# A change to a kernel

A Trainium2 kernel in raw Bass. Each change is traced through the code before it is run; then its result is given, and at the end why.

## The inputs

From the reference program:

~~~python
D_MODEL = 1024
BATCH = 1
SEQ = 512
DEPTH = 2
MIX_WIDTH = D_MODEL
MLA_WIDTH = D_MODEL // 2
SGU_WIDTH = D_MODEL // 4
POOL_WIDTH = D_MODEL // 4
MLA_HEADS = 4
V_HEAD = MLA_WIDTH // MLA_HEADS
QK_NOPE = 64
QK_ROPE = 32
QK_HEAD = QK_NOPE + QK_ROPE
Q_LORA = D_MODEL // 4
KV_LORA = D_MODEL // 8
ROPE_THETA = 10000.0
Q_BLOCK = 128
SGU_HEADS = 4
SGU_HEAD_DIM = SGU_WIDTH // SGU_HEADS
CHUNK = 128
POOL_WINDOWS = (2, 4, 8, 16)
POOL_GROUPS = len(POOL_WINDOWS)
POOL_GROUP_DIM = POOL_WIDTH // POOL_GROUPS
IN_WIDTH = Q_LORA + KV_LORA + QK_ROPE + 2 * SGU_WIDTH + POOL_WIDTH
FFN_HIDDEN = -(-8 * D_MODEL // (3 * 256)) * 256
EPS = 1e-6
HG_HEADS = 4
HG_HEAD_DIM = 128
HG_DIM = HG_HEADS * HG_HEAD_DIM
GLA_HEADS = 4
GLA_DK = 64
GLA_DV = 128
GLA_KDIM = GLA_HEADS * GLA_DK
GLA_VDIM = GLA_HEADS * GLA_DV
GLA_RANK = 16
GLA_TAU = 16.0
LA_CHUNK = 64
NSA_HEADS = 8
NSA_KV_GROUPS = 2
NSA_REP = NSA_HEADS // NSA_KV_GROUPS
NSA_DH = 64
NSA_DIM = NSA_HEADS * NSA_DH
SLC_BLK = 64
def setup_inputs(seed=0):
    out = dict(first_inputs(seed))
    for name, value in second_inputs(seed + 1).items():
        if name != "x":
            out[name + "_2"] = value
    return out
def setup_inputs(seed=0):
    import zlib
    import numpy as np
    out = dict(_drawn_inputs(seed))
    spreads = {}
    factors = {'g_mix_norm': 3.57,
     'g_q_lat': 8.0,
     'g_kv_lat': 4.229,
     'g_q_head': 7.56,
     'g_k_head': 8.0,
     'g_sgu_v': 26.944,
     'b_spatial': 8.0,
     'g_out_mla': 6.026,
     'g_out_sgu': 8.0,
     'g_out_pool': 8.0,
     'g_ffn_norm': 6.457,
     'norm1_g_2': 4.216,
     'hg_lb_2': 8.0,
     'hg_norm_g_2': 44.994,
     'gla_b_2': 4.319,
     'gla_norm_g_2': 43.733,
     'cmp_pos_k_2': 157.688,
     'cmp_pos_v_2': 123.098,
     'cmp_w1_k_2': 10.016,
     'cmp_w2_k_2': 9.751,
     'norm2_g_2': 19.251,
     'final_norm_g_2': 25.788,
     'cmp_w1_v_2': 2.724}
    for name, (base, spread) in spreads.items():
        noise = np.random.default_rng([zlib.crc32(name.encode()), seed]).standard_normal(out[name].shape)
        drawn = base * np.exp(spread * noise) if base else spread * noise
        out[name] = __import__('jax').numpy.asarray(drawn.astype(out[name].dtype))
    for name, factor in factors.items():
        out[name] = (out[name] * factor).astype(out[name].dtype)
    return out
~~~

## The kernel

This version passes the check below. Parts that the changes do not touch are left out, as marked.

~~~python
import math
from contextlib import ExitStack
import numpy as np
import concourse.bass as bass
from concourse import mybir
F32 = mybir.dt.float32
F32R = mybir.dt.float32r
I32 = mybir.dt.int32
U32 = mybir.dt.uint32
ACT = mybir.ActivationFunctionType
ALU = mybir.AluOpType
AX_X = mybir.AxisListType.X
P = 128
T = 512
NT = T // P
D = 1024
ND = D // P
# ... lines 18 to 33 left out
def columns(spec):
    out, at = {}, 0
    for name, n in spec:
        out[name] = slice(at, at + n)
        at += n
    return out, at
CONST, NCONST = columns([
    ("ident", P), ("levels", 7 * P), ("ones", P), ("negdiag", P), ("rot2", P), ("rot1", P), ("ind", 12), ("causalT", P),
    ("cos2", T), ("sin2", T), ("negcmp", NT * NCMP), ("invcount", 32), ("invwin", 2),
    ("invfreq", 1), ("eps", 1), ("eps96", 1), ("validcmp", NT), ("lb", 8)])
COLUMNS = slice(CONST["invcount"].start, NCONST)
# ... lines 45 to 51 stand in the diff
NPAR = max(NPAR1, NPAR2)
class Signal:
    def __init__(self, sem, per, start=0):
        self.sem, self.per, self.start = sem, per, start
    def __call__(self, n, k):
        return self.sem, n * self.per + (self.start + k)
def build(nc, xT, pos, wstream, params, const, outT):
    ctx = ExitStack()
    with ctx:
        def sb(name, shape, dt=F32):
            return ctx.enter_context(nc.sbuf_tensor(name, shape, dt))
        def signal(name, per, start=0):
            return Signal(ctx.enter_context(nc.semaphore(name)), per, start)
# ... lines 65 to 69 left out
        par = sb("par", [P, NPAR])
# ... lines 71 to 90 left out
        bank = [ctx.enter_context(nc.psum_tensor(f"bank{i}", [P, T], F32)) for i in range(8)]
# ... lines 92 to 95 left out
        sg_std, sg_rstd = tok[:, 96:100], tok[:, 100:104]
# ... lines 97 to 101 left out
        def C(name, rows=slice(0, P)):
            return cst[rows, CONST[name]]
        def view(off, *dims):
            n = int(np.prod(dims))
            assert off + n <= MIX, (off, dims)
            a = arena[:, off:off + n]
            if len(dims) == 1:
                return a
            if len(dims) == 2:
                return a.rearrange("p (a b) -> p a b", a=dims[0])
            return a.rearrange("p (a b c) -> p a b c", a=dims[0], b=dims[1])
# ... lines 113 to 119 stand in the diff
            ("v", 13312, (NT, 256)), ("win_b", 14336, (T + 16,)), ("kvlat", 17424, (T,)), ("sqkr", 17936, (T,)),
            ("sqlat", W0, (3, T)), ("hsq", 20384, (5, T)), ("pin", 23968, (2, T + 16)),
            ("win_a", 25024, (T + 16,)), ("ta", 23968, (T,)), ("tb", 24480, (T,))]}
        aprobT = [view(14864 + 1280 * e, 1280) for e in range(2)]
        m1["cos"], m1["sin"] = rope1[:, 0, :], rope1[:, 1, :]
        low_part = arena[:, MIX + GAP:MIX + GAP + ND * T].rearrange("p (a b) -> p a b", a=ND)
        qx, kx, rope_t, amask, mixsq = low_part[:, 0:3], low_part[:, 3:6], low_part[:, 6], low_part[:, 7], low_part
        mix = h
        m2 = {}
        at = 0
# ... lines 130 to 141 left out
        nprob = [[view((W0, W0 + 2560, 2048)[i] + 1280 * e, 1280) for e in range(2)] for i in range(3)]
# ... lines 143 to 174 left out
        def rest_bank(j):
            return bank[(0, 1, 5, 0, 2, 4, 7, 2)[j]]
# ... lines 177 to 241 left out
        wo_r = signal("w_out_input_ready", ND)
# ... lines 243 to 267 left out
        sg_rs = signal("sgu_rstd", 1)
        sg_w = signal("sgu_weights_masked", 4)
        sg_v = signal("sgu_values_normed", NT)
        sg_mm = signal("sgu_mixed", 2)
        sg_z = signal("sgu_biased", 2)
# ... lines 273 to 277 left out
        pl_o = signal("pool_out", 2)
        mx_sq = signal("mix_squares", 4)
# ... lines 280 to 286 stand in the diff
        mx_n = signal("mix_normed", 4)
        wo_mm = signal("w_out_product", ND)
        at_z = signal("attention_mask_laid", 2)
        at_s = signal("attention_pair_scores", 8)
        at_m = signal("attention_pair_masked", 8)
# ... lines 292 to 299 stand in the diff
        ns_m = later(at_m, 32)
        ns_e = later(at_e, 32)
        ns_w = later(at_w, 16)
        ns_c = later(at_c, 8)
        ns_t = later(at_t, 64)
        ns_o = later(at_o, 64)
        ns_v = later(at_v, 8)
# ... lines 307 to 395 left out
        def diag4(s):
            off = W0 + 2048 * s
# ... lines 398 to 448 left out
        def _(sp):
# ... lines 450 to 452 left out
            def params_in(n):
                sp.dma_start(par[:, :], params[bass.ds(n, 1)].rearrange("a p n -> p (a n)")).then_inc(s_par.sem, 16)
# ... lines 455 to 505 left out
        def _(pe):
            def product(out, lhsT, rhs, start=True, stop=True):
                return pe.matmul(out, lhsT, rhs, start=start, stop=stop)
            ALL = slice(0, P)
            def token_sums(b, parts):
                for m in range(NT):
                    for i, (a, rows) in enumerate(parts):
                        last = product(b[:, m:m + 1], a[rows, m * P:m * P + P], C("ones", rows)[:, 0:1],
                                       i == 0, i == len(parts) - 1)
                return last
# ... lines 516 to 519 left out
            def norm_sum(n, parts):
                token_sums(bank[6], [(usq[:, j, :], ALL) for j in parts]).then_inc(n_ss.sem, 1)
# ... lines 522 to 555 left out
            def w_out(nf, l, split, hi, lo, order):
                for j in range(ND):
                    pe.wait_ge(*split(l, j + 1))
                    for n, k in enumerate(order):
                        if j == 0:
                            pe.wait_ge(*wo_r(nf, n + 1))
                        last = halves_product(out_bank(j)[:, :], j % 2, k, hi[k], lo[k], n == 0, n == ND - 1)
                    last.then_inc(wo_mm.sem, 1)
            def ffn(nf, norm_pass, nsq):
                def gate_up(g, r, it):
                    for w, (banks, used) in enumerate(((bank[0:3], gate_s), (bank[3:6], act_ready))):
# ... lines 567 to 577 left out
                        if first:
                            pe.wait_ge(*n_ac(norm_pass, ND - 2))
                            pe.wait_ge(*n_sq(norm_pass, ND))
                            token_sums(bank[7], [(nsq[:, 0, :], ALL), (nsq[:, ND - 1, :], ALL)]).then_inc(n_ss.sem, 1)
# ... lines 582 to 625 left out
            def mixer1(l):
# ... lines 627 to 629 left out
                def dense(g, s, blocks=range(ND)):
                    if 0 in blocks:
                        pe.wait_ge(*w1_split(l, s + 1 if g else 0))
                        z_wait(g)
                    for k in blocks:
                        if g == 0 and k == ND // 2:
                            pe.wait_ge(*w1_split(l, 1))
                        if g == 0:
                            pe.wait_ge(*u_ready(l, k + 1))
                        last = block_product(z_bank(g)[:, :], weights1(s), k, u_hi[k], u_lo[k], k == 0, k == ND - 1)
                    if ND - 1 in blocks:
                        last.then_inc(z_mm.sem, 1)
                def values(part):
                    pe.wait_ge(*w1_split(l, 5 + part))
                    if part == 0:
                        pe.wait_ge(*z_out(l, 3))
                    outs = [bank[1 + m // 2][:, (m % 2) * 256:(m % 2) * 256 + 256] for m in range(NT)]
                    token_tile(weights1(4 + part), range(4 * part, 4 * part + 4), 256, outs).then_inc(z_mm.sem, 1)
                def lat_sum(i):
                    blocks = ((0, 1), (2,))[i]
                    pe.wait_ge(*z_sq(l, blocks[-1] + 1))
                    token_sums(bank[3 + i], [(m1["sqlat"][:, c, :], ALL) for c in blocks]).then_inc(lat_ss.sem, 1)
                def lat_spread(i):
                    pe.wait_ge(*lat_rc(l, i + 1))
                    spread(bank[3 + i], four(lat_rstd, i)).then_inc(lat_rs.sem, 1)
                def head_sum(i):
                    pe.wait_ge(*hd_sq(l, (3, 5)[i]))
                    parts = ((0, 0), (1, 1), (2, 2)) if i == 0 else ((3, 0), (4, 1))
                    for m in range(NT):
                        for n, (c, ind) in enumerate(parts):
                            last = product(bank[6][:, 4 * m:4 * m + 4], m1["hsq"][:, c, m * P:m * P + P],
                                           C("ind")[:, 4 * ind:4 * ind + 4], n == 0, n == len(parts) - 1)
                    last.then_inc(hd_ss.sem, 1)
                def rotate(i):
                    pe.wait_ge(*hd_n(l, 3 * i + 3))
                    product(bank[(5, 3)[i]][:, :], C("rot1"), (qx, kx)[i][:, 2, :]).then_inc(hd_rot.sem, 1)
                dense(0, 0)
                dense(1, 1)
                dense(2, 2)
                pe.wait_ge(s_const, 16)
# ... lines 670 to 683 stand in the diff
                pe.wait_ge(*lat_n(l, 2))
                for i in range(3):
                    z_wait(6 + i)
                    for c in range(2):
                        at = c * 384 + i * P
                        last = product(bank[(6 + i) % 3][:, :], ring[:, 6 % RING, at:at + P], m1["qlat"][:, c, :],
# ... lines 690 to 723 left out
                dense(17, 8)
                def score_pair(w):
                    for t in range(NT):
# ... lines 727 to 733 left out
                            product(outs[e], qx[rows, w, t * P:t * P + P], kx[rows, w, 0:n], True, False)
                        for e in range(2):
# ... lines 736 to 768 stand in the diff
                pe.wait_ge(*hd_r(l, 2))
                pe.wait_ge(*pl_r(l, 2))
                def gated(b):
                    for hh in range(2):
                        hd = 2 * b + hh
                        for m in range(NT):
                            last = product(bank[4 + b][64 * hh:64 * hh + 64, m * P:m * P + P],
                                           m1["v"][:, m, hd * 64:hd * 64 + 64],
                                           par[:, PAR1["w_sp"]][:, hd * P:hd * P + P])
# ... lines 778 to 781 left out
                turn_pair(0, 0)
                pe.wait_ge(*at_m(l, 7))
                pe.wait_ge(*sg_v(l, NT))
                pe.wait_ge(*sg_w(l, 4))
                gated(0)
# ... lines 787 to 793 stand in the diff
                dense(18, 9, (0, 1))
# ... lines 795 to 807 stand in the diff
                pe.wait_ge(*sg_z(l, 2))
                mix_sum(0)
# ... lines 810 to 818 stand in the diff
                        last = block_product(b[:, :], weights1(10 + j), k, mix_hi[k], mix_lo[k],
# ... lines 820 to 832 stand in the diff
                        pe.wait_ge(*mx_c(l, 1))
                    else:
                        pe.wait_ge(*x_ready(2 * l + 1, j - 2))
                    out_part(j, 1, heads_bank(j)).then_inc(wo_a.sem, 1)
                    out_part(j, 0, rest_bank(j)).then_inc(wo_mm.sem, 1)
            def mixer2(l):
# ... lines 839 to 938 left out
                def rotation(i):
# ... lines 940 to 943 left out
                    product(rotation_bank(i)[:, :], C("rot2"), raw_block(i)).then_inc(rp_mm.sem, 1)
# ... lines 945 to 1045 left out
                def pair_turn(w, st):
# ... lines 1047 to 1050 left out
                    for e in range(2):
# ... lines 1052 to 1054 left out
                        for t in range(st, NT):
                            off = PS0[t] + st * P
# ... lines 1057 to 1059 left out
                def pair_pv(w, blocks):
# ... lines 1061 to 1068 left out
                    at = 128 * win + 64 * (j // 2)
# ... lines 1070 to 1176 left out
        def _(po):
# ... lines 1178 to 1206 left out
            def mixer2(l):
# ... lines 1208 to 1217 left out
                def split_merge(i):
# ... lines 1219 to 1222 left out
                    else:
                        po.wait_ge(*wo_mm(l + LAYERS, i - NMERGE - 1))
# ... lines 1225 to 1234 left out
            def ffn(l, nf, base, mix, per):
                def split(s, it=0):
# ... lines 1237 to 1239 left out
                    if s < 2:
                        po.wait_ge(*wo_mm(nf, ND - 1 + s))
# ... lines 1242 to 1276 left out
        def _(sc):
            def eps(rows, name="eps"):
                return C(name, rows)
            def std(out, b, scale, done, eps_name="eps"):
                sc.activation(out, b[:, 0:NT], ACT.Sqrt, bias=eps(ALL, eps_name), scale=scale).then_inc(done.sem, 1)
            ALL = slice(0, P)
            def front(n, nf, first=False):
                if not first:
                    sc.wait_ge(*s_par(nf, 16))
                for j in range(ND):
# ... lines 1287 to 1291 left out
                    if first and j == 4:
                        sc.dma_start(par[:, ND:NPAR], params[0, :, ND:NPAR]).then_inc(s_par.sem, 16)
                        sc.dma_start(cst[:, TABLES], const[:, TABLES]).then_inc(s_const, 16)
                    sc.activation(bank[j][:, :], x[:, j, :], ACT.Copy, scale=g)
                    sc.activation(u_hi[j], x[:, j, :], ACT.Copy, scale=g).then_inc(u_h.sem, 1)
# ... lines 1297 to 1301 left out
            def ffn(n, nf, gains, nsq):
                for j in range(ND):
                    sc.wait_ge(*x_ready(n, j + 1))
                    sc.activation(h_hi[:, j, :], x[:, j, :], ACT.Copy, scale=gains[:, j:j + 1]).then_inc(h_h.sem, 1)
# ... lines 1306 to 1309 left out
                sc.activation(rstd[:, 0, :], bank[6][:, :], ACT.Copy).then_inc(n_rp.sem, 1)
# ... lines 1311 to 1317 left out
            def mixer1(l):
# ... lines 1319 to 1321 left out
                def copy_z(g, dst, square=None, rows=ALL, done=None):
# ... lines 1323 to 1325 left out
                    sc.activation(dst, z_bank(g)[:, :], ACT.Copy).then_inc(z_out.sem, 1)
# ... lines 1327 to 1334 left out
                for b in range(2):
# ... lines 1336 to 1338 left out
                    sc.activation(m1["v"][:, 2 * b:2 * b + 2, :].rearrange("p a b -> p (a b)"), bank[1 + b][:, :],
                                  ACT.Copy).then_inc(z_out.sem, 1)
                sc.wait_ge(*sg_va(l, 1))
                sc.activation(sg_std, sg_std, ACT.Sqrt).then_inc(sg_sd.sem, 1)
                for c in range(3):
                    copy_z(6 + c, qx[:, c, :], m1["hsq"][:, c, :], done=hd_sq)
                for c in range(2):
                    copy_z(9 + c, kx[:, c, :], m1["hsq"][:, 3 + c, :], done=hd_sq)
                for m in range(2):
                    copy_z(11 + m, m1["V"][:, m, :])
                sc.wait_ge(*hd_ss(l, 1))
                sc.activation(hd_std[:, 0:16], bank[6][:, 0:16], ACT.Sqrt, bias=eps(ALL, "eps96")).then_inc(hd_sd.sem, 1)
                copy_z(13, m1["pin"][:, 0, 16:16 + T])
                sc.wait_ge(*hd_v(l, 1))
                sc.activation(hd_std[:, 16:32], hd_std[:, 16:32], ACT.Sqrt, bias=eps(ALL), scale=1 / QK1)\
                    .then_inc(hd_sd.sem, 1)
# ... lines 1355 to 1360 stand in the diff
                    for e in range(2):
                        c = 8 * w + 4 * e + t
                        p_ = nprob[w][e][:, PS0[t]:PS0[t] + (t + 1) * P]
# ... lines 1364 to 1376 stand in the diff
                def out_high(c):
                    sc.activation(mix_hi[c], bank[2 + c % 2][:, :], ACT.Copy, scale=par[:, PAR1["g_out"]][:, c:c + 1])\
                        .then_inc(wo_h.sem, 1)
# ... lines 1380 to 1383 left out
                copy_pair(0, 0)
                exp_pair(1, 2)
# ... lines 1386 to 1397 stand in the diff
                    sc.wait_ge(*pl_mm(l, b + 1))
                    sc.activation(mixsq[:, 6 + b, :], pool_bank(b)[:, :], ACT.Square, scale=col).then_inc(pl_q.sem, 1)
                    sc.activation(mix[:, 6 + b, :], pool_bank(b)[:, :], ACT.Copy, scale=col).then_inc(pl_o.sem, 1)
                for b in range(2):
# ... lines 1402 to 1414 stand in the diff
                sc.wait_ge(*mx_ss(l, 3))
                std(four(mx_std, 2), bank[5], 1 / 512, mx_sd)
                sc.wait_ge(*mx_rs(l, 3))
                sc.activation(rstd[:, 1, :], bank[5][:, :], ACT.Copy).then_inc(mx_c.sem, 1)
            def mixer2(l):
                def copy_out(key):
# ... lines 1421 to 1423 left out
                    if name in ("hi", "gv"):
                        sc.wait_ge(*y_mm(l, 4 if name == "hi" else 8))
                        src = bank[i + (0 if name == "hi" else 4)]
                        sc.activation(m2["hv" if name == "hi" else "gv"][:, i, :], src[:, :], ACT.Copy,
                                      scale=rstd4[:, i:i + 1]).then_inc(y_out.sem, 1)
# ... lines 1429 to 1443 left out
                    elif name == "gdec":
                        col = par[:, PAR2["gla_b"]][:, i:i + 1]
                        sc.activation(m2["gk"][:, i, :], b[:, :], ACT.Abs, bias=col).then_inc(gl_s.sem, 1)
# ... lines 1447 to 1458 left out
                def high(n, half):
# ... lines 1460 to 1465 left out
                    sc.activation(weights2(s)[0][:, c], ring[:, t % RING, c], ACT.Copy).then_inc(w2_a.sem, 1)
                def gate_copy(r):
                    sc.wait_ge(*mg_mm(l, r + 1))
                    sc.activation(m2["sig0"][:, r, :], bank[6 + r % 2][:, :], ACT.Copy).then_inc(mg_c.sem, 1)
                norm_std(2 * l + 4)
                for j in range(ND):
                    sc.wait_ge(*hn(l, j + 1))
                    sc.activation(h_hi[:, j, :], low_part[:, j, :], ACT.Copy).then_inc(hh_t.sem, 1)
# ... lines 1474 to 1479 left out
                for i in range(2):
                    sc.wait_ge(*gl_s(l, i + 1))
                    sc.activation(m2["gk"][:, i, :], m2["gk"][:, i, :], ACT.Exp, scale=-1.0).then_inc(gl_s.sem, 1)
# ... lines 1483 to 1485 left out
                for i in range(2):
                    sc.wait_ge(*gl_s(l, i + 3))
                    sc.activation(m2["gk"][:, i, :], m2["gk"][:, i, :], ACT.Ln, bias=1.0).then_inc(gl_s.sem, 1)
# ... lines 1489 to 1507 left out
                def out_sum(hd):
                    sc.wait_ge(*lo_ss(l, hd + 1))
                    sc.activation(four(lo_var, hd), pv_bank(hd)[:, 0:NT], ACT.Copy).then_inc(lo_o.sem, 1)
# ... lines 1511 to 1545 left out
                sc.activation(lo_std, lo_var, ACT.Sqrt, bias=eps(ALL), scale=1 / P).then_inc(lo_sd.sem, 1)
                def cmp_hidden(kv):
                    b = bank[5 - kv]
                    sc.wait_ge(*ch_mm(l, 2 * kv + 2))
                    sc.activation(small[:, 40 + kv:41 + kv], b[:, 2 * NCMP:2 * NCMP + 1], ACT.Copy).then_inc(ch_b.sem, 1)
                    sc.wait_ge(*ch_b(l, kv + 1))
                    sc.activation(m2["hid"][:, 62 * (1 - kv):62 * (1 - kv) + 62], b[:, 0:62], ACT.Gelu_apprx_tanh,
                                  bias=small[:, 40 + kv:41 + kv]).then_inc(ch_g.sem, 1)
# ... lines 1554 to 1556 left out
                def cmp_copy(hd):
                    sc.wait_ge(*cs_t(l, hd + 1))
                    rows = slice(32 * (hd % 4), 32 * (hd % 4) + NCMP)
                    sc.activation(m2["cmpT"][rows, hd // 4, :], bank[4 + hd % 2][0:NCMP, :], ACT.Copy).then_inc(cs_o.sem, 1)
# ... lines 1561 to 1566 left out
                sc.activation(m2["vc"], bank[5][:, 0:P], ACT.Copy).then_inc(cc_o.sem, 1)
# ... lines 1568 to 1664 left out
        def _(ve):
            def mul(out, a, b):
                return ve.tensor_tensor(out, a, b, ALU.mult)
            def add(out, a, b):
                return ve.tensor_tensor(out, a, b, ALU.add)
# ... lines 1670 to 1681 left out
            def w_out(n, nf, gains, nsq, joined=None):
                def low(j):
                    ve.wait_ge(*h_h(nf, j + 1))
                    ve.scalar_tensor_tensor(h_lo[:, j, :], x[:, j, :], gains[:, j:j + 1], h_hi[:, j, :].bitcast(F32),
                                            ALU.mult, ALU.subtract).then_inc(f_ready.sem, 1)
                    if 0 < j < ND - 1:
                        squares_added(n, nsq, bank[6], j)
                for j in range(ND):
                    if joined is not None:
                        joined(j)
                    else:
                        ve.wait_ge(*wo_mm(nf, j + 1))
                        add(x[:, j, :], x[:, j, :], out_bank(j)[:, :]).then_inc(x_ready.sem, 1)
# ... lines 1695 to 1697 left out
            def ffn(n, nf, last=False):
                ve.wait_ge(*n_sd(n, 1))
                inverse(n_rc)
                def hidden(g, r, it):
# ... lines 1702 to 1716 left out
                    ve.tensor_scalar(hi, sil[:, r, :], 1.0, None, ALU.mult).then_inc(act_h.sem, 1)
# ... lines 1718 to 1723 left out
                for j in range(ND):
                    ve.wait_ge(*down_out(nf, j + 1))
                    add(x[:, j, :], x[:, j, :], bank[j][:, :]).then_inc(x_ready.sem, 1)
# ... lines 1727 to 1734 left out
            def mixer1(l):
                def gain(name, j, rows=slice(0, P)):
                    return par[rows, PAR1[name]][:, j:j + 1]
                def normed(out, src, g, rs, sig):
                    ve.scalar_tensor_tensor(out, src, g, rs, ALU.mult, ALU.mult).then_inc(sig.sem, 1)
                ve.memset(amask[:, 0:3 * P], 0.0).then_inc(at_z.sem, 1)
                ve.tensor_copy(amask[:, 3 * P:4 * P], C("negdiag")).then_inc(at_z.sem, 1)
                ve.wait_ge(*s_par(l, 16))
                for hd in range(4):
                    w = par[:, PAR1["w_sp"]][:, hd * P:hd * P + P]
                    mul(w, w, C("causalT")).then_inc(sg_w.sem, 1)
                ve.wait_ge(*n_sd(2 * l, 1))
                ve.scalar_tensor_tensor(e4, std4, EPS, std4, ALU.mult, ALU.mult).then_inc(n_e.sem, 1)
# ... lines 1748 to 1751 left out
                def variance(out, ss, scale, done):
                    ve.scalar_tensor_tensor(out, ss, scale, e4, ALU.mult, ALU.add).then_inc(done.sem, 1)
# ... lines 1754 to 1790 left out
                add(hd_std[:, 16:32].rearrange(by_head, m=NT), bank[6][:, 0:16].rearrange(by_head, m=NT),
                    kr2.unsqueeze(2).broadcast_to([P, NT, HEADS1])).then_inc(hd_v.sem, 1)
# ... lines 1793 to 1795 left out
                mul(hd_rope.rearrange(by_head, m=NT), hd_rstd[:, 16:32].rearrange(by_head, m=NT),
                    rstd4.unsqueeze(2).broadcast_to([P, NT, HEADS1])).then_inc(hd_rr.sem, 1)
# ... lines 1798 to 1802 left out
                for c in range(3):
                    ve.wait_ge(*hd_rs(l, c + 4))
                    normed(kx[:, c, :], kx[:, c, :], gain(("g_kn", "g_kn", "g_kr")[c], 0), bank[(3, 4, 6)[c]][:, :], hd_n)
                def rope(i):
# ... lines 1807 to 1810 left out
                    mul(rope_t, bank[(5, 3)[i]][:, :], m1["sin"]).then_inc(hd_t.sem, 1)
                    mul(v, v, m1["cos"]).then_inc(hd_t.sem, 1)
                    ve.wait_ge(*hd_t(l, 2 * i + 2))
                    add(v, v, rope_t).then_inc(hd_r.sem, 1)
# ... lines 1815 to 1824 stand in the diff
                        ve.memset(small[:, 60 + t:61 + t], 0.0)
                        for e in range(2):
                            c = 8 * w + 4 * e + t
                            n = (t + 1) * P
                            last = ve.tensor_tensor_reduce(
                                nprob[w][e][:, PS0[t]:PS0[t] + n], bank[4 + 2 * (t % 2) + e][:, 0:n],
                                amask[:, 4 * P - n:4 * P], op0=ALU.add, op1=ALU.min, scale=-1.0, scalar=3e38,
# ... lines 1832 to 1864 left out
                def low_part_of(n):
                    c = n
                    ve.wait_ge(*wo_h(l, n + 1))
                    if c >= 4:
                        ve.tensor_tensor(mix_lo[c], mix[:, c, :], mix_hi[c].bitcast(F32), ALU.subtract)\
                            .then_inc(wo_r.sem, 1)
                    else:
                        ve.scalar_tensor_tensor(mix_lo[c], bank[2 + c % 2][:, :], gain("g_out", c),
                                                mix_hi[c].bitcast(F32), ALU.mult, ALU.subtract).then_inc(wo_r.sem, 1)
                ve.wait_ge(*at_z(l, 2))
                def gate_values(b):
                    ve.wait_ge(*sg_mm(l, b + 1))
# ... lines 1877 to 1884 stand in the diff
                mask_pair(1, (0, 1))
                scale_pair(0)
# ... lines 1887 to 1891 left out
                low_part_of(0)
                pool_means(1)
                ve.wait_ge(*z_mm(l, 19))
# ... lines 1895 to 1902 stand in the diff
                ve.wait_ge(*pl_o(l, 2))
                for i in range(2):
# ... lines 1905 to 1916 stand in the diff
                        mul(hb, hb, rstd[:, 1, :]).then_inc(wo_f.sem, 1)
                        ve.wait_ge(*wo_f(l, j + 1))
# ... lines 1919 to 1921 left out
                    add(x[:, j, :], x[:, j, :], heads()).then_inc(wo_b.sem, 1)
                    ve.wait_ge(*wo_mm(l, j + 1))
                    second = rest_bank(j)[:, :]
                    ve.wait_ge(*wo_b(l, j + 1))
                    add(x[:, j, :], x[:, j, :], second).then_inc(x_ready.sem, 1)
                w_out(2 * l + 1, l, par[:, PAR1["g_ffn"]], squares[1], joined)
            def mixer2(l):
# ... lines 1929 to 1932 left out
                for j in range(ND):
                    ve.scalar_tensor_tensor(low_part[:, j, :], x[:, j, :], par[:, PAR2["g_in"]][:, j:j + 1],
                                            bank[7][:, :], ALU.mult, ALU.mult).then_inc(hn.sem, 1)
# ... lines 1936 to 1945 left out
                for i in range(4):
# ... lines 1947 to 1949 left out
                    ve.tensor_scalar(kk, kk, om, None, ALU.mult).then_inc(hf_k.sem, 1)
                    ve.tensor_scalar(f, f, om, lb, ALU.mult, ALU.add).then_inc(hf_f.sem, 1)
                    ve.wait_ge(*hf_f(l, 2 * i + 1))
                    ve.tensor_scalar(f, f, 1e-19, None, ALU.max).then_inc(hf_f.sem, 1)
                for i in range(2):
# ... lines 1955 to 1959 left out
                    ve.tensor_scalar(f, f, 1 / 16, None, ALU.mult).then_inc(gl_f.sem, 1)
                def place(v, group0, heads):
                    for n, (hd, _, _) in enumerate(heads):
# ... lines 1963 to 1970 left out
                        at = CONST["ident"].start + v * P
# ... lines 1972 to 1990 left out
                def lin_out(hd):
# ... lines 1992 to 1995 left out
                    ve.scalar_tensor_tensor(y, pv_bank(hd)[:, :], g, y, ALU.mult, ALU.mult).then_inc(lo_y.sem, 1)
# ... lines 1997 to 2005 left out
                for u, q, k, lf, heads in LIN:
                    X = m2["X"]
                    ve.memset(X, 0.0).then_inc(ln_x0.sem, 1)
                    for v in range(1, 10):
# ... lines 2010 to 2019 left out
                        if v <= 8:
                            add(halves(X, m, 0), halves(X, m, 0), ends(lf, m, 1)).then_inc(ln_x.sem, 1)
# ... lines 2022 to 2025 left out
                        if v <= 8:
                            ve.wait_ge(*ln_x(l, c8 + 1))
                            add(halves(lf, m, 1), halves(lf, m, 1), ends(lf, m, 0)).then_inc(ln_p.sem, 1)
# ... lines 2029 to 2053 left out
                ve.tensor_copy(cv[:, 2, 0:32:2], par[:, PAR2["pos_v"]]).then_inc(cv_o.sem, 1)
                ve.tensor_copy(ck[:, 2, 0:32:2], par[:, PAR2["pos_k"]]).then_inc(cv_o.sem, 1)
                ve.memset(m2["hid"][:, 124:126], 0.0).then_inc(cv_o.sem, 1)
                def rope(i):
# ... lines 2058 to 2060 left out
                    mul(ropes, rotation_bank(i)[:, :], C("sin2")).then_inc(rp_p.sem, 1)
                    mul(ropec, raw_block(i), C("cos2")).then_inc(rp_p.sem, 1)
                    ve.wait_ge(*rp_p(l, 2 * i + 2))
                    if 1 <= i < 5:
                        add(m2["nq"][:, i - 1, :], ropec, ropes).then_inc(rp_o.sem, 1)
                        return
                    dst = m2[{0: "ck", 5: "ks", 6: "kw"}[i]]
                    for g in range(2):
                        src = slice(64 * g, 64 * g + 64)
                        add(dst[0:64, g, :], ropec[src, :], ropes[src, :]).then_inc(rp_o.sem, 1)
                        d = 1 if i == 0 else 0
                        add(dst[64:P, g, 0:T - d], ropec[src, d:T], ropes[src, d:T]).then_inc(rp_o.sem, 1)
# ... lines 2073 to 2245 left out
            for j in range(ND):
                ve.scalar_tensor_tensor(h[:, j, :], x[:, j, :], par[:, PAR1["g_in"]][:, j:j + 1], bank[7][:, :],
                                        ALU.mult, ALU.mult).then_inc(o_ready.sem, 1)
# ... lines 2249 to 2257 left out
def constants(hg_lb):
# ... lines 2259 to 2272 left out
    for m in range(P):
        at = m % 32
# ... lines 2275 to 2336 left out
def stream2(w_in, w1_k, w1_v, branches, w_out, gate, up, down):
    sizes = dict(hq=512, hf=512, hi=512, hog=512, gq=256, gk=256, gv=512, glr=16, gog=512, nq=512, nkc=128,
                 nvc=128, nks=128, nvs=128, nkw=128, nvw=128, ngate=24, mgate=3072)
    s, at = {}, 0
# ... lines 2341 to 2356 left out
def by_block(g):
    return g.reshape(-1, P).T
# ... lines 2359 to 2370 left out
def kernel(**inputs):
# ... lines 2372 to 2375 left out
    for l in range(LAYERS):
# ... lines 2377 to 2379 left out
        params.append(params_of(PAR1, {
            "g_in": by_block(a["g_mix_norm"][l]), "g_q": by_block(a["g_q_lat"][l]),
            "g_kv": by_block(a["g_kv_lat"][l]), "g_qn": np.tile(a["g_q_head"][l][:64], 2)[:, None],
# ... lines 2383 to 2389 stand in the diff
    for l in range(LAYERS):
        p = {k[:-2]: v[l] for k, v in a.items() if k.endswith("_2") and k != "final_norm_g_2"}
        tiles.append(stream2(p["w_in"], p["cmp_w1_k"], p["cmp_w1_v"],
                             (p["w_br_hg"], p["w_br_gla"], p["w_br_nsa"]), p["w_out"], p["w_ffn_gate"],
                             p["w_ffn_up"], p["w_ffn_down"]))
        params.append(params_of(PAR2, {
            "g_in": by_block(p["norm1_g"]), "g_hg": by_block(p["hg_norm_g"]), "gla_b": by_block(p["gla_b"]),
            "g_gla": by_block(p["gla_norm_g"]), "g_ffn": by_block(p["norm2_g"]), "w_gla": p["gla_w2"],
            "pos_k": p["cmp_pos_k"].reshape(16, P).T, "pos_v": p["cmp_pos_v"].reshape(16, P).T,
            "w2_k": np.concatenate([p["cmp_w2_k"]] * 2, 1), "w2_v": p["cmp_w2_v"]}))
    params.append(params_of(PAR1, {"g_in": by_block(a["final_norm_g_2"])}))
# ... lines 2401 to 2415 left out
~~~

## The check

Each version is built for the chip and then run in the instruction-level simulator with its race detector on. The run must end, and the outputs must be finite and agree with the reference within bounds. A version can fail by a data race, a semaphore race, a deadlock, NaN or inf, wrong values, a read of memory that it has not written, or a refusal by the build. The simulator fills memory that was never written with NaN and refuses most reads of bytes that still belong to an earlier tile. The race detector takes semaphore waits and drains, with what follows from them, as order. Queue order serves between TensorE's matmuls and transposes, except in the row-tile case below; on another engine it does not order a compute instruction's write after an earlier compute instruction's read, whatever the distance. It also counts as data races, when nothing orders them, two engines on one PSUM bank and 32-partition quadrant, reads included; two matmuls from different row tiles of one tiling mode into one bank and quadrant; and two Pool instructions in which different Q7 cores both read or both write the same 16 partitions, the cores being counted from each operand's start partition. A wait on an engine's compute instruction covers its earlier compute instructions. Most reads of SBUF or PSUM bytes last written under another tensor's name are refused, padding included.

## Change 1, to the kernel above

~~~diff
--- before.py
+++ after.py
@@ -45,7 +45,7 @@
 TABLES = slice(0, CONST["invcount"].start)
 PAR1, NPAR1 = columns([
     ("g_in", ND), ("g_q", 2), ("g_kv", 1), ("g_qn", 1), ("g_qr", 1), ("g_kn", 1), ("g_kr", 1), ("pool_scale", 2), ("g_out", ND),
-    ("g_ffn", ND), ("g_sgu", 256), ("w_sp", 4 * P), ("b_sp", 2 * P), ("w_pool", 256)])
+    ("g_ffn", ND), ("g_sgu", 2), ("w_sp", 4 * P), ("b_sp", 2 * P), ("w_pool", 256)])
 PAR2, NPAR2 = columns([
     ("g_in", ND), ("g_hg", 4), ("gla_b", 2), ("g_gla", 4), ("g_ffn", ND), ("w_gla", 256),
     ("pos_k", 16), ("pos_v", 16), ("w2_k", P), ("w2_v", 64)])
@@ -113,7 +113,9 @@
         W0 = 18848
         ST = [view(W0 + 2048 * i, 4, T) for i in range(2)]
         PS0 = [0, P, 3 * P, 6 * P]
-        PT0 = [0, 4 * P, 7 * P, 9 * P]
+        PT0 = [0, 4 * P, 8 * P, 7 * P]
+        TURNS = ((0,), (1, 3), (2,))
+        TURN0 = [(PT0[g[0]], sum(NT - st for st in g) * P) for g in TURNS]
         sq = view(W0 + 5120, 2, T)
         m1 = {name: view(at, *dims) for name, at, dims in [
             ("V", 4096, (NT, T)), ("win_m", 6144, (2, T)), ("u", 7168, (2, T)), ("qlat", 10240, (2, T)),
@@ -280,7 +282,7 @@
         sg_sq = signal("sgu_gated_squares", 2)
         pl_q = signal("pool_out_squares", 2)
         mx_ss = signal("mix_sum", 3)
-        mx_v = signal("mix_variance", 1)
+        mx_v = signal("mix_squares_added_and_variance", 6)
         mx_sd = signal("mix_std", 3)
         mx_rc = signal("mix_rstd", 3)
         mx_rs = signal("mix_rstd_spread", 3)
@@ -292,8 +294,8 @@
         at_e = signal("attention_pair_exped", 8)
         at_w = signal("attention_pair_weights", 2)
         at_c = signal("attention_pair_scaled", 2)
-        at_t = signal("attention_block_turned", 16)
-        at_o = signal("attention_block_copied", 16)
+        at_t = signal("attention_block_turned", 12)
+        at_o = signal("attention_block_copied", 12)
         at_v = signal("attention_pair_pv", 2)
         ns_z = later(at_z, 2)
         ns_s = later(at_s, 32)
@@ -670,14 +672,14 @@
                 pe.wait_ge(*n_ac(2 * l, ND - 2))
                 pe.wait_ge(*n_sq(2 * l, ND))
                 norm_sum(2 * l, (0, ND - 1))
-                lat_sum(0)
                 dense(3, 3)
                 norm_spread(2 * l)
+                lat_sum(0)
+                values(0)
+                lat_spread(0)
                 lat_sum(1)
                 pe.wait_ge(*z_sq(l, 4))
                 token_sums(bank[5], [(m1["sqkr"], slice(0, 32))]).then_inc(kr_ss.sem, 1)
-                values(0)
-                lat_spread(0)
                 values(1)
                 lat_spread(1)
                 pe.wait_ge(*tile_in(l, 0, PER1, 6))
@@ -736,33 +738,35 @@
                             rows = slice(32 * (2 * w + e), 32 * (2 * w + e) + 32)
                             last = product(outs[e], qx[rows, 2, t * P:t * P + P], kx[rows, 2, 0:n], False, True)
                         last.then_inc(at_s.sem, 1)
-                def turn_pair(w, st):
-                    if st == 0:
+                def turn_pair(w, g):
+                    if g == 0:
                         pe.wait_ge(*at_c(l, w + 1))
                     for e in range(2):
-                        c = 8 * w + 2 * st + e
+                        c = 6 * w + 2 * g + e
                         if c >= 2:
                             pe.wait_ge(*at_o(l, c - 1))
-                        for t in range(st, NT):
-                            off = PS0[t] + st * P
-                            last = pe.transpose(bank[e][:, (t - st) * P:(t - st + 1) * P],
-                                                nprob[w][e][:, off:off + P], C("ident"))
+                        for st in TURNS[g]:
+                            at = PT0[st] - TURN0[g][0]
+                            for t in range(st, NT):
+                                off = PS0[t] + st * P
+                                last = pe.transpose(bank[e][:, at + (t - st) * P:at + (t - st + 1) * P],
+                                                    nprob[w][e][:, off:off + P], C("ident"))
                         last.then_inc(at_t.sem, 1)
                 def pv_pair(w):
                     if w:
                         pe.wait_ge(*wo_r(l, 2))
                         pe.wait_ge(*mx_sq(l, 2))
-                    for st in range(NT):
-                        pe.wait_ge(*at_o(l, 8 * w + 2 * st + 2))
+                    for st in (0, 1, 3, 2):
+                        pe.wait_ge(*at_o(l, 6 * w + 2 * (0, 1, 2, 1)[st] + 2))
                         for e in range(2):
                             c = (2 * w + e) * P
                             last = product(bank[2 + e][:, st * P:T], m1["V"][:, st, c:c + P],
-                                           aprobT[e][:, PT0[st]:PT0[st] + (NT - st) * P], st == 0, st == NT - 1)
+                                           aprobT[e][:, PT0[st]:PT0[st] + (NT - st) * P], st == 0, st == 2)
                     last.then_inc(at_v.sem, 1)
-                MIXED = ((4, 5), (6, 7), (0, 1, 2, 3))
+                MIXED = (4, 6, 0)
                 def mix_sum(i):
-                    pe.wait_ge(*((sg_sq, pl_q, mx_sq)[i](l, (2, 2, 4)[i])))
-                    token_sums(bank[(4, 6, 5)[i]], [(mixsq[:, c, :], ALL) for c in MIXED[i]]).then_inc(mx_ss.sem, 1)
+                    pe.wait_ge(*mx_v(l, (3, 3, 6)[i]))
+                    token_sums(bank[(4, 6, 5)[i]], [(mixsq[:, MIXED[i], :], ALL)]).then_inc(mx_ss.sem, 1)
                 def mix_spread(i):
                     pe.wait_ge(*mx_rc(l, i + 1))
                     spread(bank[(4, 6, 5)[i]], four(mx_rstd, i)).then_inc(mx_rs.sem, 1)
@@ -787,7 +791,6 @@
                 turn_pair(0, 1)
                 gated(1)
                 turn_pair(0, 2)
-                turn_pair(0, 3)
                 pv_pair(0)
                 turn_pair(1, 0)
                 pe.wait_ge(*at_m(l, 8))
@@ -795,13 +798,12 @@
                 dense(18, 9, (2, 3))
                 turn_pair(1, 1)
                 dense(18, 9, (4, 5))
+                dense(18, 9, (6, 7))
                 turn_pair(1, 2)
-                dense(18, 9, (6, 7))
-                turn_pair(1, 3)
                 for b in range(2):
                     pe.wait_ge(*pl_m(l, b + 1))
                     if b:
-                        pe.wait_ge(*at_o(l, 16))
+                        pe.wait_ge(*at_o(l, 12))
                     product(pool_bank(b)[:, :], par[:, PAR1["w_pool"]][:, b * P:b * P + P],
                             m1["win_m"][:, b, :]).then_inc(pl_mm.sem, 1)
                 pv_pair(1)
@@ -810,9 +812,6 @@
                 pe.wait_ge(*pl_o(l, 2))
                 pe.wait_ge(*z_out(l, 19))
                 mix_sum(1)
-                mix_spread(0)
-                mix_spread(1)
-                mix_sum(2)
                 def out_part(j, part, b):
                     blocks = ((4, 5, 6, 7), (0, 1, 2, 3))[part]
                     for k in blocks:
@@ -820,13 +819,18 @@
                                              k == blocks[0], k == blocks[-1])
                     return last
                 pe.wait_ge(*wo_r(l, 4))
+                pe.wait_ge(*mx_sq(l, 4))
                 for j in range(2):
                     pe.wait_ge(*w1_split(l, 10 + j + 1))
                     out_part(j, 1, heads_bank(j)).then_inc(wo_a.sem, 1)
+                    if j == 0:
+                        mix_spread(0)
+                        mix_spread(1)
+                        mix_sum(2)
+                pe.wait_ge(*wo_r(l, ND))
+                out_part(0, 0, rest_bank(0)).then_inc(wo_mm.sem, 1)
                 mix_spread(2)
-                pe.wait_ge(*wo_r(l, ND))
-                for j in range(2):
-                    out_part(j, 0, rest_bank(j)).then_inc(wo_mm.sem, 1)
+                out_part(1, 0, rest_bank(1)).then_inc(wo_mm.sem, 1)
                 for j in range(2, ND):
                     pe.wait_ge(*w1_split(l, 10 + j + 1))
                     if j == 2:
@@ -1355,6 +1359,10 @@
                 for m in range(2, NT):
                     copy_z(12 + m, m1["V"][:, m, :])
                 copy_z(16, m1["pin"][:, 1, 16:16 + T])
+                sc.wait_ge(*sg_rs(l, 1))
+                for m in range(NT):
+                    sc.activation(m1["v"][:, m, :], m1["v"][:, m, :], ACT.Copy, scale=sg_rstd[:, m:m + 1])\
+                        .then_inc(sg_v.sem, 1)
                 copy_z(17, m1["u"][:, 0, :])
                 def exp_pair(w, t):
                     sc.wait_ge(*at_m(l, NT * w + t + 1))
@@ -1364,13 +1372,13 @@
                         last = sc.activation(p_, p_, ACT.Exp, bias=small[:, c:c + 1], scale=-1.0,
                                              accum_out=small[:, 16 + c:17 + c])
                     last.then_inc(at_e.sem, 1)
-                def copy_pair(w, st):
-                    if w and st == 0:
+                def copy_pair(w, g):
+                    at, n = TURN0[g]
+                    if w and g == 0:
                         sc.wait_ge(*at_v(l, 1))
                     for e in range(2):
-                        sc.wait_ge(*at_t(l, 8 * w + 2 * st + e + 1))
-                        sc.activation(aprobT[e][:, PT0[st]:PT0[st] + (NT - st) * P],
-                                      bank[e][:, 0:(NT - st) * P], ACT.Copy).then_inc(at_o.sem, 1)
+                        sc.wait_ge(*at_t(l, 6 * w + 2 * g + e + 1))
+                        sc.activation(aprobT[e][:, at:at + n], bank[e][:, 0:n], ACT.Copy).then_inc(at_o.sem, 1)
                 def out_square(c):
                     sc.wait_ge(*at_v(l, c // 2 + 1))
                     sc.activation(mixsq[:, c, :], bank[2 + c % 2][:, :], ACT.Square).then_inc(mx_sq.sem, 1)
@@ -1386,12 +1394,11 @@
                 copy_pair(0, 1)
                 exp_pair(1, 3)
                 copy_pair(0, 2)
-                copy_pair(0, 3)
                 for c in range(2):
                     out_square(c)
                     out_high(c)
-                for st in range(NT):
-                    copy_pair(1, st)
+                for g in range(3):
+                    copy_pair(1, g)
                 copy_z(18, m1["u"][:, 1, :])
                 for b in range(2):
                     col = par[:, PAR1["pool_scale"]][:, b:b + 1]
@@ -1402,13 +1409,14 @@
                     sc.wait_ge(*sg_g(l, b + 1))
                     sc.activation(mixsq[:, 4 + b, :], mix[:, 4 + b, :], ACT.Square).then_inc(sg_sq.sem, 1)
                 for c in (2, 3):
+                    sc.wait_ge(*at_v(l, 2))
+                    out_high(c)
+                for c in (2, 3):
                     out_square(c)
-                sc.wait_ge(*mx_v(l, 1))
+                sc.wait_ge(*mx_v(l, 4))
                 sc.activation(four(mx_std, 0), four(mx_std, 0), ACT.Sqrt).then_inc(mx_sd.sem, 1)
                 sc.wait_ge(*mx_ss(l, 2))
                 std(four(mx_std, 1), bank[6], 1 / 256, mx_sd)
-                for c in (2, 3):
-                    out_high(c)
                 for c in range(4, ND):
                     sc.wait_ge(*mx_n(l, c - 3))
                     sc.activation(mix_hi[c], mix[:, c, :], ACT.Copy).then_inc(wo_h.sem, 1)
@@ -1815,10 +1823,6 @@
                 rope(0)
                 pool_input(1)
                 rope(1)
-                ve.wait_ge(*sg_rs(l, 1))
-                for m in range(NT):
-                    ve.scalar_tensor_tensor(m1["v"][:, m, :], m1["v"][:, m, :], sg_rstd[:, m:m + 1],
-                                            par[:, PAR1["g_sgu"]], ALU.mult, ALU.mult).then_inc(sg_v.sem, 1)
                 def mask_pair(w, tiles):
                     for t in tiles:
                         ve.wait_ge(*at_s(l, NT * w + t + 1))
@@ -1877,8 +1881,9 @@
                     ve.wait_ge(*z_out(l, 18 + b))
                     v = mix[:, 4 + b, :]
                     bias = par[:, PAR1["b_sp"]][:, b * P:b * P + P].unsqueeze(1).broadcast_to([P, NT, P])
-                    add(v.rearrange("p (a b) -> p a b", a=NT), bank[4 + b][:, :].rearrange("p (a b) -> p a b", a=NT),
-                        bias).then_inc(sg_z.sem, 1)
+                    ve.scalar_tensor_tensor(v.rearrange("p (a b) -> p a b", a=NT),
+                                            bank[4 + b][:, :].rearrange("p (a b) -> p a b", a=NT), gain("g_sgu", b),
+                                            bias, ALU.mult, ALU.add).then_inc(sg_z.sem, 1)
                     ve.wait_ge(*sg_z(l, b + 1))
                     mul(v, v, m1["u"][:, b, :]).then_inc(sg_g.sem, 1)
                 mask_pair(0, range(NT))
@@ -1895,8 +1900,21 @@
                 low_part_of(1)
                 assert steps[0] == pw.per, steps[0]
                 gate_values(1)
+                def squares_joined(c, d):
+                    add(mixsq[:, c, :], mixsq[:, c, :], mixsq[:, d, :]).then_inc(mx_v.sem, 1)
+                squares_joined(0, 1)
+                ve.wait_ge(*pl_q(l, 2))
+                squares_joined(6, 7)
+                ve.wait_ge(*sg_sq(l, 2))
+                squares_joined(4, 5)
                 ve.wait_ge(*mx_ss(l, 1))
                 variance(four(mx_std, 0), bank[4][:, 0:NT], 1 / 256, mx_v)
+                low_part_of(2)
+                low_part_of(3)
+                for c in (2, 3):
+                    ve.wait_ge(*mx_sq(l, c + 1))
+                    ve.wait_ge(*mx_v(l, c + (-1 if c == 2 else 2)))
+                    squares_joined(0, c)
                 for i in range(2):
                     ve.wait_ge(*mx_sd(l, i + 1))
                     inverse(mx_rc, four(mx_rstd, i), four(mx_std, i))
@@ -1905,12 +1923,10 @@
                     ve.wait_ge(*mx_rs(l, i + 1))
                     for c in ((4, 5), (6, 7))[i]:
                         normed(mix[:, c, :], mix[:, c, :], gain("g_out", c), bank[(4, 6)[i]][:, :], mx_n)
-                low_part_of(2)
-                low_part_of(3)
+                for n in range(4, ND):
+                    low_part_of(n)
                 ve.wait_ge(*mx_sd(l, 3))
                 inverse(mx_rc, four(mx_rstd, 2), four(mx_std, 2))
-                for n in range(4, ND):
-                    low_part_of(n)
                 def joined(j):
                     def heads():
                         hb = heads_bank(j)[:, :]
@@ -2383,7 +2399,7 @@
             "g_qr": np.tile(a["g_q_head"][l][64:], 4)[:, None], "g_kn": np.tile(a["g_k_head"][l][:64], 2)[:, None],
             "g_kr": np.tile(a["g_k_head"][l][64:], 4)[:, None], "pool_scale": by_block(a["pool_scale"][l]),
             "g_out": np.concatenate([by_block(a[n][l]) for n in ("g_out_mla", "g_out_sgu", "g_out_pool")], 1),
-            "g_ffn": by_block(a["g_ffn_norm"][l]), "g_sgu": np.broadcast_to(a["g_sgu_v"][l], (P, 256)),
+            "g_ffn": by_block(a["g_ffn_norm"][l]), "g_sgu": by_block(a["g_sgu_v"][l]),
             "w_sp": a["w_spatial"][l].transpose(2, 0, 1).reshape(P, 4 * P),
             "b_sp": np.broadcast_to(b, (2, 2, 64, P)).transpose(1, 2, 0, 3).reshape(P, 2 * P),
             "w_pool": diagonal_blocks(a["w_pool"][l])}))
~~~

### Trace

1. Hunks in order.
- `g_sgu` goes from 256 columns to 2; later `PAR1` offsets move by name.
- `PT0`, `TURNS`, `TURN0`: new layout of `aprobT`, three transpose groups.
- `mx_v` per 1→6; `at_t`, `at_o` per 16→12.
- PE: `lat_sum(0)`, `values(0)`, `lat_spread(0)` reordered (banks 3, 4, 5, 6).
- `turn_pair`, `pv_pair` regrouped (banks 0-3); `mix_sum` reads one block and waits on `mx_v`.
- PE tail: new `mx_sq(l,4)` wait; `mix_spread`, `mix_sum(2)` moved among the `out_part` calls.
- ACT: scales `m1["v"]` by `sg_rstd`, increments `sg_v`; `copy_pair` regrouped; `out_high(2,3)` before `out_square(2,3)`; waits `mx_v(l,4)`.
- DVE: v scaling removed; gain folded into `gate_values`; `squares_joined` adds in `mixsq`; `low_part_of` moved.
- Host: `g_sgu` by block.

2. Layout. `TURN0` = (0,512), (512,512), (1024,256). `aprobT`: st0 0..512, st1 512..896, st3 896..1024, st2 1024..1280; total 1280, the view's size. Group 1 in the bank: st1 at 0..384, st3 `at`=384..512, one 512-column bank. Group 2: `at`=0, 256 columns. No overlap, no overrun.

3. `at_t`/`at_o`. c = 6w+2g+e runs 0..11, one increment each: 12 per layer. Transpose c waits `at_o(l,c-1)`, the copy of c-2, same bank e: c=2 waits 1, c=7 waits 6, c=11 waits 10. `pv_pair`: st 0,1,3,2 wait 6w+2, +4, +4, +6; `(0,1,2,1)[3]`=1 matches group 1. st=0 starts all 512 columns, and the rest add with no second start. The definitions `ns_t = later(at_t, 64)` and `ns_o` build on these signals; `later` is left out, so whether it follows `per` cannot be traced here.

4. ACT/PE order in attention. `turn_pair(0,2)` needs `at_o` 3, 4 from `copy_pair(0,1)`. `pv_pair(0)` needs 6 from `copy_pair(0,2)`, behind `exp_pair(1,3)`, which needs only `at_m(l,8)`. `turn_pair(1,2)` needs 9, 10 from `copy_pair(1,1)`, whose turn is earlier on PE. `copy_z(18)` follows `dense(18,9,(6,7))`, now one call earlier. No cycle.

5. Early PE reorder. `lat_spread(0)` now precedes `lat_sum(1)` and the `kr_ss` sum. Does DVE need those before `lat_rc(l,1)`, or ACT reach `z_sq(l,3)` only after a later PE step? Those lines (1319-1334, 1754-1790) are left out. `values(0)` keeps `z_out(l,3)`; `z_mm` increments keep their order. `lat_spread(0)` writes bank 3 after `lat_rc(l,1)`, which is downstream of the bank's reader.

6. Gain fold. `gated(b)` puts channel d of head 2b+hh on partition 64hh+d of bank 4+b, channel 128b+p. `by_block` gives column b row p = g[128b+p]. The product contracts over tokens, so the channel gain commutes; the bias is added after the gain, as before. One PSUM tensor input, SBUF scalar and bias starting at partition 0: legal. The ACT scale `sg_rstd[:, m:m+1]` is per token partition, as v block m is.

7. New ACT write of `m1["v"]`. Earlier ACT copies into v: `sg_rs` is downstream of `sg_sd`, an ACT increment issued after those copies, so the wait covers them. DVE's statistics reads, of `sg_std` and not of v, come no later than its `sg_rs` increment. The old DVE code also waited `sg_rs(l,1)`, so the increment sits earlier than the rope stage and ACT does not block on later work. PE still waits `sg_v(l,NT)`: 4 increments.

8. `mx_v` counts: 1 (0+=1), 2 (6+=7), 3 (4+=5), 4 variance, 5 (0+=2), 6 (0+=3). All DVE, per 6. `mix_sum(0)`, `(1)` wait 3, `(2)` waits 6; c=2 waits 1, c=3 waits 5, both ordering the rewrite of block 0.

9. `squares_joined(0,1)` has no wait of its own. Are ACT's squares of blocks 0 and 1 ordered before it? ACT issues square0, high0, square1, high1. `low_part_of(1)` waits `wo_h(l,2)`, on high1, which covers square1. That line closes the read. Blocks 6, 7 and 4, 5 wait `pl_q(l,2)`, `sg_sq(l,2)`.

10. Does a join overwrite bytes another reader needs? `mixsq` is `low_part`: blocks 0-2 qx, 3-5 kx, 7 amask. ACT's squares wrote those blocks already, and each join is ordered after them. `mix_lo` is left out; if it shared `low_part`, the passing code's `low_part_of(0)` before `mix_sum(2)` would have destroyed squares, so it lies elsewhere.

11. Banks 2, 3: ACT against DVE. New ACT order: high2 (bank 2), high3 (bank 3), square2 (bank 2), square3 (bank 3). `low_part_of(2)` reads bank 2 after `wo_h(l,3)`, which covers high2 only. Square2 is issued later. The Trainium skill, "PSUM — Partial Sum Buffer", states that two engines on one bank and quadrant collide, reads included. What else precedes `low_part_of(2)` on DVE? `ve.wait_ge(*mx_ss(l, 1))`, on PE's `mix_sum(0)`. So the question is whether PE waits on square3 before `mix_sum(0)`.

12. PE waits before `mix_sum(0)`: `pv_pair(1)` has `wo_r(l,2)`, `mx_sq(l,2)`, `at_o(l,12)`; then `sg_z(l,2)`, and `mx_v(l,3)`. `mx_v` 3 follows `sg_sq(l,2)`, whose ACT instruction precedes high2. `pe.wait_ge(*mx_sq(l, 4))` stands after `pe.wait_ge(*wo_r(l, 4))`, after `mix_sum(1)`, so it orders PE's later bank writes and nothing on DVE up to `low_part_of(3)`. DVE's own `mx_sq(l,c+1)` waits come after `low_part_of(3)`. No chain reaches square2 or square3.

13. In the old order square2, square3 came before high2, high3, so `wo_h(l,3)` covered both; c=0,1 keep that order. The swap removes the cover. DVE's read of bank 2 is unordered against square2, and its read of bank 3 (`wo_h(l,4)`) against square3. In time DVE may come later, since it passes through `mix_sum(0)` and the variance, while ACT runs four 512-column activations after `at_v(l,2)`. Lateness is not order, though the reverse edge is absent too: square2 waits only `at_v(l,2)`.

14. Tail, for cycles. DVE: `mx_v` 3 → PE `mix_sum(0)` → variance (4) → `low_part_of(2,3)` → joins 5, 6 → `mx_sd` 1, 2 → `mx_rc`. PE: `mix_sum(1)`, `wo_r` 4, `mx_sq` 4, `out_part`, spreads, `mix_sum(2)`, `wo_r` 8 (needs `mx_n`, ACT highs), `mix_spread(2)` after `mx_rc` 3, which DVE gives after `low_part_of(7)`. Each wait has its producer earlier. `wo_r` and `wo_h` keep order 0..7. Bank 5 for `mix_sum(2)`: DVE's read ended with `sg_z(l,2)`. `mix_spread(0)` into bank 4 follows the variance through `mx_sd`, `mx_rc`.

15. Weighing. Counts, layout and arithmetic hold; steps 3 and 5 rest partly on omitted lines and show no fault in the printed ones. The fault that follows from printed lines is steps 11-13: ScalarE's `out_square(2)` and VectorE's `low_part_of(2)` both read bank 2 with no semaphore chain between them, on every schedule, and likewise bank 3. The forecast is a PSUM bank conflict reported as a data race in layer 0.

Verdict before the run: it fails with a data race (chance of passing: 8 in 100).

### Result

The version failed with a data race.

~~~text
PsumBankConflict: PSUM bank conflict (core 0): DVE READ(bank2) and the earlier Activation READ(bank2) both use PSUM bank 2, partitions 0-31, and nothing orders them: the earlier instruction is Activation instruction #112 and engine DVE is only synchronized with Activation instructions through #110.
Prior Instruction I-9456 : ACT Activation wait:S[attention_pair_pv]>=R[Activation_tmp_9259] out=[dt.float32@arena_set+27136:[[34304, 128], [1, 512]]] in=[dt.float32@bank2_set:[[512, 128], [1, 512]], 0, 1, 0] func=ActivationFunctionType.Square  update:S[mix_squares]++1
Current Instruction I-12005 : DVE TensorScalarPtr wait:S[w_out_input_high]>=R[DVE_tmp_11864] out=[dt.float32r@act_hi_set+9216:[[11264, 128], [1, 512]]] in=[dt.float32@bank2_set:[[512, 128], [1, 512]], dt.float32@par_set+19:[[1059, 128], [1, 1]], dt.float32@act_hi_set+1024:[[11264, 128], [1, 512]]] op0=AluOpType.mult reverse0=False op1=AluOpType.subtract reverse1=False apply_transpose=False is_tensor_scalar_addr=False is_scalar_tensor_tensor=True is_tensor_tensor_scan=False negate_second_output=False  update:S[w_out_input_ready]++1
~~~

## Trying a fix

Steps 11 to 13 found this: I-9456, Activation #112, is `out_square(2)` on bank 2, while DVE's I-12005 in `low_part_of(2)` knows Activation only through #110, `out_high(2)`. The repair can supply square completion before each low-part read; bank 3 has the same gap.

~~~diff
--- before.py
+++ after.py
@@ -1874,4 +1874,5 @@
                             .then_inc(wo_r.sem, 1)
                     else:
+                        ve.wait_ge(*mx_sq(l, c + 1))
                         ve.scalar_tensor_tensor(mix_lo[c], bank[2 + c % 2][:, :], gain("g_out", c),
                                                 mix_hi[c].bitcast(F32), ALU.mult, ALU.subtract).then_inc(wo_r.sem, 1)
~~~

The wait covers `out_square(c)` and ScalarE's earlier read in `out_high(c)`, so VectorE has banks 2 and 3 to itself in turn. No count changes. Both squares need only `at_v(l, 2)` at that point, so no cycle arises; for blocks 0 and 1 the square already precedes the high part. The remaining risk is a second fault in the moved tail or in layer 1, where left-out bank tables matter, but the printed chains hold. Chance of passing: 86 in 100.

The patched version passed the check.

The passing run confirms the missing edge and shows no further fault in the simulator; the patched version was not run on a chip. It cures the fault for banks 2 and 3, though no run tested bank 3 alone. For blocks 0 and 1 the new wait is redundant, as are the join loop's `mx_sq` waits. `low_part_of(2)` and `low_part_of(3)` give up starting ahead of their squares, part of what moving `out_high` forward allowed.

## Why change 1 failed

A wait on an increment covers ScalarE only up to the instruction that gives it. In the earlier kernel both squares of blocks 2 and 3 preceded `out_high(2)`, so the `wo_h` waits covered them as well.

The rule is in the check and in the Trainium skill, "PSUM — Partial Sum Buffer": two engines must not access one bank and quadrant together, reads included. By that page, a chip on which the two reads overlap raises `PSUM_COLLISION` and mostly returns wrong data to the readers; how often they overlap here is not known.

The trace in hindsight. Steps 11 to 13 decided it and hold. Step 1's bank list for the early PE reorder is wrong, without effect on the verdict: `lat_sum(0)` and `lat_spread(0)` write bank 3 and `values(0)` writes banks 1 and 2, while banks 4 and 5 belong to `lat_sum(1)` and the `kr_ss` sum. The bank 3 pair that the steps also named was not reported; the patched version orders it through `mx_sq(l, c + 1)` at c = 3. Steps 3 and 5 rested on left-out lines and said so; step 7 did so unflagged (`sg_rs` downstream of `sg_sd`), and step 10 inferred where `mix_lo` lies. Step 7's placing of `sg_rs` before the rope stage does not follow from the old wait either, since that wait stood after `rope(1)`. The message puts that output in `act_hi_set` and the squares in `arena_set`. The patched version keeps the lines of steps 3, 5 and 7, which settles those doubts for the simulator only. Step 15's "in layer 0" is likely; the message gives no layer.

To carry over. When compute instructions of one engine are reordered, check every wait that another engine holds on one of them: of that engine's compute instructions it covers only that one and the earlier ones. Where both engines access the same PSUM bank and quadrant, an access moved behind the signalling instruction, a read included, must be ordered against the other engine's access by some other chain, in either direction.
